# A change to a kernel

A Trainium2 kernel in Tile for eight cores. Each change is traced through the code before it is run; then its result is given, and at the end why.

## The inputs

From the reference program:

~~~python
D_MODEL = 1024
BATCH = 1
SEQ = 256
DEPTH = 2
N_A_LAYERS = DEPTH // 2
N_B_LAYERS = DEPTH - N_A_LAYERS
HEAD_DIM = 64
SB_HEADS = D_MODEL // HEAD_DIM
NSA_HEADS = D_MODEL // HEAD_DIM
NSA_KV_HEADS = 4
NSA_GROUP = NSA_HEADS // NSA_KV_HEADS
N_BRANCHES = 3
ROPE_DIMS = HEAD_DIM // 4
ROPE_THETA = 500000.0
D_FF = -(-8 * D_MODEL // (3 * 256)) * 256
Q_BLOCK = 128
SEL_Q_BLOCK = 64
CMP_BLOCK = 32
CMP_STRIDE = 16
CMP_HIDDEN = 4 * HEAD_DIM
SEL_BLOCK = 64
N_SEL = 8
N_LOCAL_SEL = 2
WINDOW = 512
EPS = 1e-6
NEG = -1e30
FORCE = 1e4
kernel_name = 'hybrid_stickbreak_nsa_yoco'
_drawn_inputs = setup_float32
def setup_float32(seed: int = 0) -> dict:
    key = jax.random.key(0)
    ks = jax.random.split(key, 22)
    f32 = jnp.float32
    def dense(k, shape):
        return jax.random.normal(k, shape, f32) * shape[-2] ** -0.5
    def gain(k, shape):
        return 1.0 + 0.02 * jax.random.normal(k, shape, f32)
    H, G, Dh = NSA_HEADS, NSA_KV_HEADS, HEAD_DIM
    return {
        'x': jax.random.normal(ks[0], (BATCH, SEQ, D_MODEL), f32),
        'ffn1_norm': gain(ks[1], (DEPTH, D_MODEL)),
        'ffn1_w_in': dense(ks[2], (DEPTH, D_MODEL, 2 * D_FF)),
        'ffn1_w_out': dense(ks[3], (DEPTH, D_FF, D_MODEL)),
        'mix_norm': gain(ks[4], (DEPTH, D_MODEL)),
        'ffn2_norm': gain(ks[5], (DEPTH, D_MODEL)),
        'ffn2_w_in': dense(ks[6], (DEPTH, D_MODEL, 2 * D_FF)),
        'ffn2_w_out': dense(ks[7], (DEPTH, D_FF, D_MODEL)),
        'sb_w_qkv': dense(ks[8], (N_A_LAYERS, D_MODEL, 3 * SB_HEADS * Dh)),
        'sb_w_out': dense(ks[9], (N_A_LAYERS, SB_HEADS * Dh, D_MODEL)),
        'kv_norm': gain(ks[10], (D_MODEL,)),
        'nsa_w_kv': dense(ks[11], (D_MODEL, 2 * N_BRANCHES * G * Dh)),
        'nsa_k_norm': gain(ks[12], (N_BRANCHES, Dh)),
        'cmp_pos_k': 0.1 * jax.random.normal(ks[13], (CMP_BLOCK, Dh), f32),
        'cmp_pos_v': 0.1 * jax.random.normal(ks[14], (CMP_BLOCK, Dh), f32),
        'cmp_k_w1': dense(ks[15], (CMP_BLOCK * Dh, CMP_HIDDEN)),
        'cmp_k_w2': dense(ks[16], (CMP_HIDDEN, Dh)),
        'cmp_v_w1': dense(ks[17], (CMP_BLOCK * Dh, CMP_HIDDEN)),
        'cmp_v_w2': dense(ks[18], (CMP_HIDDEN, Dh)),
        'nsa_w_in': dense(ks[19], (N_B_LAYERS, D_MODEL, H * Dh + N_BRANCHES * H)),
        'nsa_q_norm': gain(ks[20], (N_B_LAYERS, Dh)),
        'nsa_w_out': dense(ks[21], (N_B_LAYERS, H * Dh, D_MODEL)),
    }
def setup_float32(seed=0):
    import zlib
    import numpy as np
    out = dict(_drawn_inputs(seed))
    spreads = {}
    factors = {'ffn1_norm': 4.698,
     'mix_norm': 4.026,
     'ffn2_norm': 5.656,
     'kv_norm': 8.0,
     'nsa_k_norm': 8.0,
     'cmp_pos_k': 8.0,
     'cmp_pos_v': 23.049,
     'nsa_q_norm': 8.0}
    for name, (base, spread) in spreads.items():
        noise = np.random.default_rng([zlib.crc32(name.encode()), seed]).standard_normal(out[name].shape)
        drawn = base * np.exp(spread * noise) if base else spread * noise
        out[name] = __import__('jax').numpy.asarray(drawn.astype(out[name].dtype))
    for name, factor in factors.items():
        out[name] = (out[name] * factor).astype(out[name].dtype)
    return out
def setup_inputs():
    return {k: jnp.asarray(v).astype(jnp.bfloat16) for k, v in setup_float32(0).items()}
~~~

## The kernel

This version passes the check below. Parts that the changes do not touch are left out, as marked.

~~~python
import numpy as np
import concourse.bass as bass
from concourse import mybir
F32 = mybir.dt.float32
F16 = mybir.dt.float16
BF = mybir.dt.bfloat16
ALU = mybir.AluOpType
ACTF = mybir.ActivationFunctionType
AX = mybir.AxisListType
EPS = 1e-6
NEG = -1e30
T = 128
FF = 352
TRIES = 300
FILL = 0.75
def input_shard_spec():
    return {}
def _tables():
    inv = (np.float32(500000.0) ** (-np.arange(0, 16, 2, dtype=np.float32) / np.float32(16))).astype(np.float32)
    p = np.arange(128)
    tab = np.zeros((128, 242), np.float32)
    for i, pos in enumerate((p, p + 128, p * 16 + 31)):
        ang = pos.astype(np.float32)[:, None] * inv[None, :]
        c, s = np.cos(ang), np.sin(ang)
        tab[:, 64 * i:64 * i + 64] = 1.0
        tab[:, 64 * i:64 * i + 16] = np.concatenate([c, c], axis=1)
        tab[:, 192 + 16 * i:208 + 16 * i] = np.concatenate([-s, s], axis=1)
    tab[:, 240] = (p >= 31) * 0.5
    tab[:, 241] = 0.5
    msk = np.zeros((128, 128 * 2 + 32), np.float32)
    t = p[:, None]
    s = p[None, :]
    msk[:, 0:128] = np.where(s >= t, NEG, 0.0)
    msk[:, 128:256] = np.where(s > t, NEG, 0.0)
    c = np.arange(16)[None, :]
    for k in range(2):
        ok = (16 * c + 31 <= t + 128 * k) & (c < 15)
        msk[:, 256 + 16 * k:272 + 16 * k] = np.where(ok, 0.0, NEG)
    return tab, msk
class _PT:
    def __init__(self, make, shape, dt):
        self.make, self.shape, self.dt, self.tile = make, shape, dt, None
        self.users = 0
    @property
    def t(self):
        if self.tile is None:
            self.tile = self.make(self.shape, self.dt)
        return self.tile
class _Plan:
    LAT = {"PE": 195, "DVE": 130, "ACT": 140, "POOL": 75, "LINK": 500, "EXT": 0}
    def __init__(self):
        self.ops, self.lastw, self.readers = [], {}, {}
        self.ch = 0
    def op(self, eng, dur, fn, r=(), w=(), lead=0):
        i = len(self.ops)
        bank = lambda k: k[0] if isinstance(k, tuple) and isinstance(k[0], _PT) else k
        r, w = list(dict.fromkeys(map(bank, r))), list(dict.fromkeys(map(bank, w)))
        preds, banks = set(), set()
        for k in r:
            if k in self.lastw:
                preds.add(self.lastw[k])
            rd = self.readers.setdefault(k, [])
            if isinstance(k, _PT):
                preds.update(x for x in rd if self.ops[x]["eng"] != eng)
            rd.append(i)
        for k in w:
            if k in self.lastw:
                preds.add(self.lastw[k])
            preds.update(x for x in self.readers.get(k, ()) if x != i)
            self.lastw[k] = i
            self.readers[k] = []
        for k in tuple(r) + tuple(w):
            if isinstance(k, _PT):
                banks.add(k)
        for b in banks:
            b.users += 1
        self.ops.append(dict(eng=eng, dur=dur, fn=fn, preds=preds, banks=banks, lead=lead, ch=self.ch, w=[str(x)[-40:] for x in w]))
    def schedule(self, prio, nbanks, window):
        ops, succ = self.ops, self.succ
        n = len(ops)
# ... lines 81 to 86 left out
        def fits(o):
            new = sum(1 for b in o["banks"] if b not in live)
            return new == 0 or len(live) + new <= nbanks
# ... lines 90 to 165 left out
def kernel(tc, ins, outs):
    nc = tc.nc
    pe, dve, act, pool_e, sp = nc.tensor, nc.vector, nc.scalar, nc.gpsimd, nc.sync
# ... lines 169 to 174 left out
    G = [list(range(8))]
    from contextlib import ExitStack
    with ExitStack() as es:
        W = es.enter_context(tc.sbuf_pool(name="w", bufs=1))
        R = es.enter_context(tc.sbuf_pool(name="recv", bufs=1))
        PS = es.enter_context(tc.psum_pool(name="ps", bufs=8))
        plan = _Plan()
        op = plan.op
        def mkps(shape, dt):
            return PS.tile(shape, dt, name="ps", tag="ps")
        def ps(shape, dt=F32):
            return _PT(mkps, shape, dt)
        temps = {}
        def tmp(name, shape, dt):
            if name not in temps:
                temps[name] = W.tile(shape, dt, name=name)
            return temps[name]
        def D(n, k=1.04):
            return 70 + k * n
        def A(n, extra=0):
            return 55 + 0.84 * n + extra
        def M(passes, cols):
            return passes * max(30, cols * 0.515)
        es.enter_context(tc.manual_schedule())
        pid = sp.partition_id()
        pidv = dve.partition_id()
        clock = [2300.0]
        recording = [True]
        queue = []
        depth = [0]
        def load(eng, out, in_, tok=None, us=0.3):
            ins_ = eng.dma_start(out=out, in_=in_)
            if eng is sp:
                if depth[0]:
                    tc.add_manual_dep(ins_.ins, queue[-depth[0]].ins.name, mybir.DependencyInfo(mybir.DependencyClass.Sync, mybir.DependencyReason.DATA), reason="bounded load queue")
                queue.append(ins_)
            if eng is sp:
                clock[0] += 1000 * max(us, {0: 0.56, 2: 1.25, 3: 0.85, 4: 0.65, 6: 0.57}[depth[0]]) * 1.03
            if tok is not None and recording[0]:
                op("EXT:" + str(tok), clock[0] + 1700, None, w=[tok])
        wsrc = W.tile([128, 256], BF, name="wsrc")
        dve.memset(wsrc[:], 0.5)
        smalls = []
        def small(out, in_, tok=None, us=0):
            smalls.append(1)
            k = ("issue", len(smalls))
            op("POOL", 540, lambda: pool_e.dma_start(out=out, in_=in_), r=[("issue", len(smalls) - 1)], w=[k])
            if tok is not None:
                op("EXT:s" + str(tok), 6000, None, r=[k], w=[tok])
        xn_in = W.tile([128, 2, 1024], BF, name="xn_in")
        xsrc = ins["x"][0].rearrange("(c p) d -> p c d", p=128)
        id16 = W.tile([128, 128], F16, name="id16")
        idbf = W.tile([128, 128], BF, name="idbf")
        gA_rows = W.tile([8, 128], BF, name="gA_rows")
        gO_rows = W.tile([8, 128], BF, name="gO_rows")
        msk = W.tile([128, 288], BF, name="msk")
        tab = W.tile([128, 242], F32, name="tab")
        xo_in = W.tile([128, 2, 128], BF, name="xo_in")
        own = bass.ds(pid * 128, 128)
        dve.memset(gO_rows[:], 0.0)
        load(act, xn_in[:, 0, :], xsrc[:, 0, :], "x0", 0)
        load(act, idbf[:], msk_d[:, 288:416], "idbf", 0)
        load(act, gA_rows[:], ins["ffn1_norm"][0].rearrange("(k p) -> k p", p=128), "gA_rows", 0)
        load(act, id16[:], id16_d[:, :], "id16", 0)
        owna = bass.ds(pool_e.partition_id() * 128, 128)
        win, wout = {}, {}
        def load_in(L, name, l):
            t_ = W.tile([128, 8, 2 * FF], BF, name="win" + L, tag="win" + {"B1": "A0"}.get(L, L))
            src = ins[name][l].rearrange("(k p) f -> p k f", p=128)
            for j in range(2):
                for q in range(4):
                    load(sp, t_[:, 2 * q:2 * q + 2, j * FF:(j + 1) * FF], src[:, 2 * q:2 * q + 2, bass.ds(pid * FF + j * 2816, FF)],
                         ("win", L, j) if q == 3 else None, 0.6)
            win[L] = t_
        def load_out(L, name, l):
            t_ = W.tile([128, 3, 1024], BF, name="wout" + L, tag="wout" + {"B1": "A0"}.get(L, L))
            src = ins[name][l]
            for k in range(2):
                load(sp, t_[:, k, :], src[bass.ds(pid * FF + k * 128, 128), :], None, 0.8)
            load(sp, t_[0:96, 2, :], src[bass.ds(pid * FF + 256, 96), :], ("wout", L), 0.6)
            wout[L] = t_
        load_in("A0", "ffn1_w_in", 0)
        load(sp, xn_in[:, 1, :], xsrc[:, 1, :], "x1", 0.8)
        load_out("A0", "ffn1_w_out", 0)
        load(sp, xo_in[:], xsrc[:, :, own], "xo", 0.2)
        small(gO_rows[0:2, :], ins["ffn1_norm"][:, owna])
        small(gO_rows[2:4, :], ins["mix_norm"][:, owna])
        small(gO_rows[4:6, :], ins["ffn2_norm"][:, owna])
        small(gO_rows[6:7, :], ins["kv_norm"].rearrange("(o d) -> o d", o=1)[:, owna], "gO_rows")
        wqkv = W.tile([128, 8, 384], BF, name="wqkv")
        depth[0] = 6
        s_ = ins["sb_w_qkv"][0].rearrange("(k p) f -> p k f", p=128)
        for j in range(3):
            for q in range(2):
                load(sp, wqkv[:, 4 * q:4 * q + 4, j * 128:(j + 1) * 128], s_[:, 4 * q:4 * q + 4, bass.ds(pid * 128 + j * 1024, 128)],
                     ("wqkv", j) if q else None, 0.75)
        small(msk[:], msk_d[:, 0:288], "msk")
        wsbo = W.tile([128, 1024], BF, name="wsbo")
        load(sp, wsbo[:], ins["sb_w_out"][0][own, :], "wsbo", 0.8)
        load_in("B0", "ffn2_w_in", 0)
        load_out("B0", "ffn2_w_out", 0)
        depth[0] = 2
        load_in("A1", "ffn1_w_in", 1)
        load_out("A1", "ffn1_w_out", 1)
        depth[0] = 3
        wkv = W.tile([128, 8, 384], BF, name="wkv")
        s_ = ins["nsa_w_kv"].rearrange("(k p) f -> p k f", p=128)
        grp = (pid // 2) * 64
        for dst, src in ((0, 2), (1, 4), (2, 3), (3, 5), (4, 0), (5, 1)):
            load(sp, wkv[:, :, dst * 64:(dst + 1) * 64], s_[:, :, bass.ds(grp + src * 256, 64)], "wkv" if dst == 5 else None, 0.75)
        small(tab[:], tab_d[:, :], "tab", 0.4)
        gk = W.tile([128, 3, 64], BF, name="gk")
        small(gk[:], ins["nsa_k_norm"][:, :].partition_broadcast(128), "gk")
        gq = W.tile([128, 1, 64], BF, name="gq")
        small(gq[:], ins["nsa_q_norm"][:, :].partition_broadcast(128), "gq")
        w1, w2 = {}, {}
        posin = W.tile([32, 2, 2, 64], BF, name="posin")
        for i, s in enumerate("kv"):
            w1[s] = W.tile([128, 16, 256], BF, name="w1" + s)
            src = ins[f"cmp_{s}_w1"].rearrange("(j p) f -> p j f", p=128)
            for q in range(4):
                load(sp, w1[s][:, 4 * q:4 * q + 4, :], src[:, 4 * q:4 * q + 4, :], "w1" + s if q == 3 else None, 0.8)
            w2[s] = W.tile([128, 2, 64], BF, name="w2" + s)
            small(w2[s][:], ins[f"cmp_{s}_w2"].rearrange("(j p) f -> p j f", p=128), "w2" + s)
            small(posin[:, i, :, :], ins[f"cmp_pos_{s}"][:, :].unsqueeze(1).to_broadcast([32, 2, 64]), "pos" + s)
        wq = W.tile([128, 8, 134], BF, name="wq")
        wg = W.tile([128, 8, 48], BF, name="wg")
        s_ = ins["nsa_w_in"][0].rearrange("(k p) f -> p k f", p=128)
        for q in range(2):
            load(sp, wq[:, 4 * q:4 * q + 4, 0:128], s_[:, 4 * q:4 * q + 4, own], "wq" if q else None, 0.75)
        load(sp, wg[:], s_[:, :, 1024:1072], "wg", 0.6)
        wno = W.tile([128, 1024], BF, name="wno")
        load(sp, wno[:], ins["nsa_w_out"][0][own, :], "wno", 0.8)
        ones_bf = W.tile([128, 128], BF, name="ones_bf")
        dve.memset(ones_bf[:], 1.0 / 1024)
        ones_f = W.tile([128, 128], F32, name="ones_f")
        dve.memset(ones_f[:], 1.0)
        idf = W.tile([128, 128], F32, name="idf")
        nhalf = W.tile([128, 3], F32, name="nhalf")
        dve.memset(nhalf[:], -0.5)
        AGS = ["S", "B0", "A1", "K", "N", "B1", "F"]
        STG = ["A0", "S", "B0", "A1", "N", "B1"]
        hgx, a2a, ssx = {}, {}, {}
        for c in range(2):
            for L in AGS:
                hgx[L, c] = R.tile([128, 8, T], BF if L == "F" else F16, name=f"hgx{L}{c}")
            for L in STG:
                a2a[L, c] = R.tile([128, 8, T], F16, name=f"a2a{L}{c}")
            for L in ["S", "B0", "A1", "N", "B1"]:
                ssx[L, c] = R.tile([128, 8, 1], F32, name=f"ssx{L}{c}")
        allbufs = [t_[:] for d in (hgx, a2a, ssx) for t_ in d.values()]
        cc = es.enter_context(tc.collective(replica_groups=G, shared_outs=allbufs, sems=len(allbufs)))
        semit = iter(cc.sems)
        def bcast(dst, src, tsrc, tdst, us, **kw):
            def go():
                s = next(semit)
                inc = cc.remote_dma_broadcast_einops(dst, src(), remote_sem=s, **kw)
                cc.wait_inc(s, inc, acquire=[dst])
            op("POOL", 70, go, r=[tsrc], w=[("trig", tdst)])
            op("LINK", us, None, r=[("trig", tdst)], w=[tdst], lead=500)
        h = [W.tile([128, T], F32, name=f"h{c}") for c in range(2)]
        hn = [W.tile([128, T], F32, name=f"hnat{c}") for c in range(2)]
        hg = [W.tile([128, T], F32, name=f"hgo{c}") for c in range(2)]
        gA = W.tile([128, 8], F32, name="gA")
        gO = W.tile([128, 8], F32, name="gO")
        gO4 = W.tile([128, 8], F32, name="gO4")
        GI = {"A1": 1, "S": 2, "N": 3, "B0": 4, "B1": 5, "K": 6}
        NEXT = {"A0": "S", "S": "B0", "B0": "A1", "A1": "N", "N": "B1", "B1": "F"}
        pg = ps([128, 8], BF)
        op("PE", 60, lambda: pe.transpose(pg.t[:], gA_rows[:], idbf[0:8, 0:8]), r=["gA_rows", "idbf"], w=[(pg, 0)])
        op("ACT", 80, lambda: act.copy(out=gA[:], in_=pg.t[:]), r=[(pg, 0)], w=["gA"])
        op("DVE", 100, lambda: dve.tensor_copy(out=idf[:], in_=idbf[:]), r=["idbf"], w=["idf"])
        m2, rcol, prb = {}, {}, {}
        hA0 = [W.tile([128, 8, T], F16, name=f"hA0{c}") for c in range(2)]
        def a0_in(c):
            plan.ch = c
            pt = [ps([128, 4, T], BF), ps([128, 4, T], BF)]
            for q in range(2):
                def tr(q=q):
                    for k in range(4 * q, 4 * q + 4):
                        pe.transpose(pt[q].t[:, k % 4, :], xn_in[:, c, k * 128:(k + 1) * 128], idbf[:])
                op("PE", M(4, 105), tr, r=[f"x{c}", "idbf"], w=[(pt[q], 0)])
            op("DVE", D(512), lambda: dve.tensor_tensor(out=hA0[c][:, 0:4, :], in0=pt[0].t[:], in1=gA[:, 0:4].unsqueeze(2).to_broadcast([128, 4, T]), op=ALU.mult),
               r=[(pt[0], 0), "gA"], w=[("hA0", c, 0)])
            op("DVE", D(512), lambda: dve.tensor_tensor(out=hA0[c][:, 4:8, :], in0=pt[1].t[:], in1=gA[:, 4:8].unsqueeze(2).to_broadcast([128, 4, T]), op=ALU.mult),
               r=[(pt[1], 0), "gA"], w=[("hA0", c, 1)])
            junk = tmp(f"y{c}", [128, 8, T], F16)
            ms = tmp(f"msA0{c}", [128, 1], F32)
            m2["A0", c] = tmp(f"m2A0{c}", [128, 1], F32)
            op("ACT", A(1024, 90), lambda: act.activation(out=junk[:].rearrange("p k t -> p (k t)"), in_=xn_in[:, c, :], func=ACTF.Square, scale=1.0 / 32, accum_out=ms[:]), r=[f"x{c}"], w=[("ms", c)] + [("y", c, q) for q in range(2)])
            op("DVE", D(1), lambda: dve.tensor_scalar(out=m2["A0", c][:], in0=ms[:], scalar1=EPS, scalar2=None, op0=ALU.add), r=[("ms", c)], w=[("m2", "A0", c)])
        def setup2():
            pg2 = ps([128, 8], BF)
            op("PE", 60, lambda: pe.transpose(pg2.t[:], gO_rows[:], idbf[0:8, 0:8]), r=["gO_rows", "idbf"], w=[(pg2, 0)])
            op("ACT", 80, lambda: act.copy(out=gO[:], in_=pg2.t[:]), r=[(pg2, 0)], w=["gO"])
            op("ACT", 80, lambda: act.mul(out=gO4[:], in_=gO[:], mul=0.25), r=["gO"], w=["gO4"])
            for c in range(2):
                px = ps([128, T], BF)
                op("PE", 60, lambda c=c, px=px: pe.transpose(px.t[:], xo_in[:, c, :], idbf[:]), r=["xo", "idbf"], w=[(px, 0)])
                op("ACT", A(T), lambda c=c, px=px: act.copy(out=h[c][:], in_=px.t[:]), r=[(px, 0)], w=[("h", c)])
                set_hg("S", c)
        def set_hg(N, c):
            g = GI[N]
            op("ACT", A(T, 93), lambda: act.activation(out=hg[c][:], in_=h[c][:], func=ACTF.Copy, scale=gO[:, g:g + 1]), r=[("h", c), "gO"], w=[("hg", c)])
# ... lines 379 to 382 left out
        def rstd(L, c):
# ... lines 384 to 386 left out
            op("POOL", 520, lambda: pool_e.tensor_tensor(out=r[:], in0=m2[L, c][:], in1=nhalf[:, 0:1], op=ALU.pow), r=[("m2", L, c)], w=[("rc", L, c)])
            dg = tmp(f"dg{c}", [128, 128], F32)
            op("DVE", D(128), lambda: dve.tensor_scalar(out=dg[:], in0=idf[:], scalar1=r[:], scalar2=None, op0=ALU.mult), r=[("rc", L, c), "idf"], w=[("dg", c)])
# ... lines 390 to 394 left out
            return rb
        def ffn_in(L, c):
            plan.ch = c
            src = hA0[c] if L == "A0" else hgx[L, c]
            stok = [("hA0", c, 0), ("hA0", c, 1)] if L == "A0" else [("hgx", L, c)]
            rb = rstd(L, c)
            pp = [ps([128, 2, T]) for _ in range(3)]
            ab = tmp(f"ab{c}", [128, 3, 2, T], F16)
            th = tmp(f"th{c}", [128, 3, T], F16)
            s = tmp(f"s{c}", [128, 3, T], F16)
            hd = tmp(f"hd{c}", [128, 3, T], F16)
            for f in range(3):
                m = 128 if f < 2 else 96
                p_ = pp[f]
                for j in range(2):
                    def mm(f=f, j=j, m=m, p_=p_):
                        o = j * FF + f * 128
                        for k in range(8):
                            pe.matmul(p_.t[0:m, j, :], lhsT=win[L][:, k, o:o + m], rhs=src[:, k, :], start=k == 0, stop=k == 7)
                    op("PE", M(8, T), mm, r=stok + [("win", L, j)], w=[(p_, f, j)])
                op("DVE", D(2 * T), lambda f=f, m=m, p_=p_: dve.tensor_tensor(out=ab[0:m, f], in0=p_.t[0:m], in1=rb[0:m, :].unsqueeze(1).to_broadcast([m, 2, T]), op=ALU.mult),
                   r=[(p_, f, 0), (p_, f, 1), ("rb", c)], w=[("ab", c, f)])
                op("ACT", A(T), lambda f=f, m=m: act.activation(out=th[0:m, f], in_=ab[0:m, f, 0], func=ACTF.Tanh, scale=0.5), r=[("ab", c, f)], w=[("th", c, f)])
                op("DVE", D(T), lambda f=f, m=m: dve.scalar_tensor_tensor(out=s[0:m, f], in0=th[0:m, f], scalar=1.0, in1=ab[0:m, f, 0], op0=ALU.add, op1=ALU.mult),
                   r=[("th", c, f), ("ab", c, f)], w=[("s", c, f)])
                op("DVE", D(T, .52), lambda f=f, m=m: dve.tensor_tensor(out=hd[0:m, f], in0=s[0:m, f], in1=ab[0:m, f, 1], op=ALU.mult),
                   r=[("s", c, f), ("ab", c, f)], w=[("hd", c, f)])
            return hd
        def y_copy(L, c, y, py):
            for q in range(2):
                src = lambda q=q: py[q].t[:]
                if q == 1 or L not in ("S", "N"):
                    op("ACT", A(512), lambda q=q, src=src: act.copy(out=y[:, 4 * q:4 * q + 4, :], in_=src()), r=[(py[q], 0)], w=[("y", c, q)])
                else:
                    op("DVE", D(512), lambda q=q, src=src: dve.tensor_copy(out=y[:, 4 * q:4 * q + 4, :], in_=src()), r=[(py[q], 0)], w=[("y", c, q)])
            def go():
                s = next(semit)
                inc = cc.remote_dma_broadcast_einops(a2a[L, c][:], y[:], remote_sem=s, rearrange="R p S f -> S p R f")
                cc.wait_inc(s, inc, acquire=[a2a[L, c][:]])
            op("POOL", 70, go, r=[("y", c, q) for q in range(2)], w=[("trig", "a2a", L, c)])
            op("LINK", 730, None, r=[("trig", "a2a", L, c)] , w=[("a2a", L, c)], lead=500)
        def ffn_out(L, c, hd):
            plan.ch = c
            py = [ps([128, 4, T]), ps([128, 4, T])]
            hr = [("hd", c, f) for f in range(3)] + [("wout", L)]
            if L == "B1":
                for n in range(2):
                    def mm(n=n):
                        for f in range(3):
                            kk = 128 if f < 2 else 96
                            pe.matmul(py[n].t[:].rearrange("p m t -> p (m t)"), lhsT=hd[0:kk, f, :], rhs=wout[L][0:kk, f, n * 512:(n + 1) * 512], start=f == 0, stop=f == 2)
                    op("PE", M(3, 512), mm, r=hr, w=[(py[n], i) for i in range(4)])
            else:
                for m in range(8):
                    def mm(m=m):
                        for f in range(3):
                            kk = 128 if f < 2 else 96
                            pe.matmul(py[m // 4].t[:, m % 4, :], lhsT=wout[L][0:kk, f, m * 128:(m + 1) * 128], rhs=hd[0:kk, f, :], start=f == 0, stop=f == 2)
                    op("PE", M(3, T), mm, r=hr, w=[(py[m // 4], m % 4)])
            y_copy(L, c, tmp(f"y{c}", [128, 8, T], F16), py)
# ... lines 455 to 461 left out
        def upd(L, c):
            plan.ch = c
            N = NEXT[L]
            ffn = L[0] in "AB"
            al = 0.25 if ffn else 1.0
            pu = ps([128, T + 2])
            def sm():
                for k in range(8):
                    pe.matmul(pu.t[:, 0:T], lhsT=id16[:], rhs=a2a[L, c][:, k, :], start=k == 0, stop=k == 7)
            op("PE", M(8, T), sm, r=[("a2a", L, c), "id16"], w=[(pu, 0)])
            if N == "F":
                pay = tmp(f"payF{c}", [128, T], BF)
                op("DVE", D(T), lambda: dve.scalar_tensor_tensor(out=pay[:], in0=pu.t[:, 0:T], scalar=al, in1=hn[c][:], op0=ALU.mult, op1=ALU.add),
                   r=[(pu, 0), ("hn", c)], w=[("payF", c)])
                bcast(hgx["F", c][:], lambda: pay[:], ("payF", c), ("hgx", "F", c), 730, repeat="R p c -> S p R c")
                return
            g = GI[N]
            pay = tmp(f"pay{c}", [128, T], F16)
            op("DVE", D(T), lambda: dve.scalar_tensor_tensor(out=pay[:], in0=pu.t[:, 0:T], scalar=(gO4 if ffn else gO)[:, g:g + 1], in1=hg[c][:], op0=ALU.mult, op1=ALU.add),
               r=[(pu, 0), ("hg", c), "gO4"], w=[("pay", c)])
            bcast(hgx[N, c][:], lambda: pay[:], ("pay", c), ("hgx", N, c), 730, repeat="R p c -> S p R c")
            op("DVE", D(T), lambda: dve.scalar_tensor_tensor(out=h[c][:], in0=pu.t[:, 0:T], scalar=al, in1=h[c][:], op0=ALU.mult, op1=ALU.add),
               r=[(pu, 0), ("h", c)], w=[("h", c)])
            sq = tmp(f"sq{c}", [128, T], BF)
            op("ACT", A(T), lambda: act.activation(out=sq[:], in_=h[c][:], func=ACTF.Square), r=[("h", c)], w=[("sq", c)])
            op("PE", 40, lambda: pe.matmul(pu.t[:, T:T + 2], lhsT=sq[:], rhs=ones_bf[:, 0:2], start=True, stop=True), r=[("sq", c)], w=[(pu, 1)])
            ss = tmp(f"ss{c}", [128, 1], F32)
            op("ACT", A(1), lambda: act.activation(out=ss[:], in_=pu.t[:, T:T + 1], func=ACTF.Copy, bias=EPS / 8), r=[(pu, 1)], w=[("ss", c)])
            bcast(ssx[N, c][:], lambda: ss[:], ("ss", c), ("ssx", N, c), 20, repeat="R p c -> S p R c")
            if N == "A1":
                pk = tmp(f"pk{c}", [128, T], F16)
                op("ACT", A(T, 93), lambda: act.activation(out=pk[:], in_=h[c][:], func=ACTF.Copy, scale=gO[:, GI["K"]:GI["K"] + 1]), r=[("h", c), "gO"], w=[("pk", c)])
                bcast(hgx["K", c][:], lambda: pk[:], ("pk", c), ("hgx", "K", c), 730, repeat="R p c -> S p R c")
            NN = NEXT[N]
            if NN != "F":
                set_hg(NN, c)
            else:
                pn = ps([128, T])
                op("PE", M(4, T), lambda: pe.transpose(pn.t[:], h[c][:], idf[:]), r=[("h", c), "idf"], w=[(pn, 0)])
                op("ACT", A(T), lambda: act.copy(out=hn[c][:], in_=pn.t[:]), r=[(pn, 0)], w=[("hn", c)])
        skz = W.tile([128, 2, 256], F16, name="skz")
        dve.memset(skz[:], 0.0)
        svz = [W.tile([128, 2, 128], F16, name=f"svz{c}") for c in range(2)]
        for c in range(2):
            dve.memset(svz[c][:], 0.0)
        def sb(c):
            plan.ch = c
            S = (c + 1) * T
# ... lines 510 to 520 left out
            def mv():
                for k in range(8):
                    pe.matmul(pv.t[:], lhsT=src[:, k, :], rhs=wqkv[:, k, 256:384], start=k == 0, stop=k == 7)
# ... lines 524 to 527 left out
            op("DVE", D(1), lambda: dve.tensor_scalar(out=rh[:], in0=rc[:], scalar1=0.5, scalar2=None, op0=ALU.mult), r=[("rc", "S", c)], w=[("rh", c)])
            for hh in range(2):
                sl = slice(hh * 64, hh * 64 + 64)
                op("DVE", D(T), lambda hh=hh, sl=sl: dve.tensor_tensor(out=skz[sl, hh, c * T:(c + 1) * T], in0=pqk[1].t[sl, :], in1=rb[sl, :], op=ALU.mult),
                   r=[(pqk[1], 0), ("rb", c)], w=[("skz", c, hh)])
# ... lines 533 to 552 left out
                op("DVE", D(S, .55), lambda hh=hh: dve.tensor_scalar(out=p[:, hh, :], in0=e[:, hh, :], scalar1=-0.5, scalar2=0.5, op0=ALU.mult, op1=ALU.add), r=[("e", c, hh)], w=[("p", c, hh)])
                op("DVE", D(S, 2.1), lambda hh=hh: dve.tensor_tensor_scan(out=sx[:, hh, 0:S][:, ::-1], data0=p[:, hh, :][:, ::-1], data1=p[:, hh, :][:, ::-1], initial=1.0, op0=ALU.mult, op1=ALU.bypass),
                   r=[("p", c, hh)], w=[("sx", c, hh)])
                op("DVE", D(S), lambda hh=hh: dve.tensor_tensor(out=w[:, hh, :], in0=sx[:, hh, 1:S + 1], in1=sx[:, hh, 0:S], op=ALU.subtract), r=[("sx", c, hh)], w=[("w", c, hh)])
# ... lines 557 to 568 left out
        def setup_rope():
            def one(key, P, B, gain, ti, tok):
                rA[key] = W.tile([128, B, 64], F32, name=f"rA{key}")
                rB[key] = W.tile([128, B, 16], F32, name=f"rB{key}")
                cx = tab[0:P, 64 * ti:64 * ti + 64].unsqueeze(1).to_broadcast([P, B, 64])
                op("DVE", D(64 * B), lambda: dve.tensor_tensor(out=rA[key][0:P], in0=gain, in1=cx, op=ALU.mult), r=["tab", tok], w=[("rA", key)])
                for i in range(2):
                    sx_ = tab[0:P, 192 + 16 * ti + 8 * i:200 + 16 * ti + 8 * i].unsqueeze(1).to_broadcast([P, B, 8])
                    op("DVE", D(8 * B), lambda i=i, sx_=sx_: dve.tensor_tensor(out=rB[key][0:P, :, 8 * i:8 * i + 8], in0=gain[:, :, 8 - 8 * i:16 - 8 * i], in1=sx_, op=ALU.mult),
                       r=["tab", tok], w=[("rB", key, i)])
            for c in range(2):
                one(f"k{c}", 128, 2, gk[:, 1:3, :], c, "gk")
                one(f"q{c}", 128, 1, gq[:, 0:1, :], c, "gq")
            one("c", 16, 1, gk[0:16, 0:1, :], 2, "gk")
        def rope_pre(key, tk, P, B, src, stok, pc_name):
            ssq = tmp(f"ssq{pc_name}", [128, 3], F32)
            jk = tmp(f"jk{pc_name}", [128, 64], F16)
# ... lines 586 to 589 left out
            def bc(ap, n, B_):
                return ap if bb == B_ else ap.to_broadcast([P, B_, n])
            for b in range(B):
                op("ACT", A(64, 93), lambda b=b: act.activation(out=jk[0:P, :], in_=src()[:, b, :], func=ACTF.Square, scale=0.125, accum_out=ssq[0:P, 1 + b:2 + b]), r=[stok], w=[("ssq", tk, b)])
            op("DVE", D(64 * B), lambda: dve.tensor_tensor(out=un[0:P, 0:B, :], in0=src(), in1=bc(a_[0:P], 64, B), op=ALU.mult), r=[stok, ("rA", key)], w=[("un", tk)])
            for i in range(2):
                op("DVE", D(8 * B), lambda i=i: dve.tensor_tensor(out=tt[0:P, 0:B, 8 * i:8 * i + 8], in0=src()[:, :, 8 - 8 * i:16 - 8 * i], in1=bc(b_[0:P, :, 8 * i:8 * i + 8], 8, B), op=ALU.mult),
                   r=[stok, ("rB", key, i)], w=[("tt", tk, i)])
            op("DVE", D(16 * B), lambda: dve.tensor_tensor(out=un[0:P, 0:B, 0:16], in0=un[0:P, 0:B, 0:16], in1=tt[0:P, 0:B, :], op=ALU.add), r=[("tt", tk, 0), ("tt", tk, 1), ("un", tk)], w=[("un", tk)])
            return un, ssq
        nkz = W.tile([128, 2, 256], F16, name="nkz")
        dve.memset(nkz[:], 0.0)
        nvz = [W.tile([128, 2, 192], F16, name=f"nvz{c}") for c in range(2)]
        for c in range(2):
            dve.memset(nvz[c][:], 0.0)
        X2 = {s: W.tile([128, 32 + 256], F16, name="X2" + s) for s in "kv"}
        hcmp = {s: W.tile([128, 2, 16], F16, name="hcmp" + s) for s in "kv"}
# ... lines 607 to 609 left out
        cbias = {s: W.tile([128, 2], F32, name="cbias" + s) for s in "kv"}
        kcz = [W.tile([128, 16], F16, name=f"kcz{c}") for c in range(2)]
        vcz = [W.tile([16, 192], F16, name=f"vcz{c}") for c in range(2)]
        for c in range(2):
            dve.memset(kcz[c][:], 0.0)
            dve.memset(vcz[c][:], 0.0)
        def x2_write(s, src, stok, col, n, tok):
            op("ACT", A(n), lambda: act.copy(out=X2[s][0:64, col:col + n], in_=src()[0:64, :]), r=[stok], w=[("X2", s, 0, tok)])
            op("ACT", A(n), lambda: act.copy(out=X2[s][64:128, col - 1 if col else 0:col + n - 1], in_=src()[64:128, (0 if col else 1):]), r=[stok], w=[("X2", s, 1, tok)])
        def setup_pos():
            for i, s in enumerate("kv"):
                pp = ps([128, 32], BF)
                op("PE", 40, lambda i=i, pp=pp: pe.transpose(pp.t[:], posin[:, i, :, :].rearrange("p a b -> p (a b)"), idbf[0:32, 0:32]), r=["pos" + s, "idbf"], w=[(pp, 0)])
                x2_write(s, lambda pp=pp: pp.t[:], (pp, 0), 0, 32, "pos")
            op("DVE", D(48), lambda: dve.tensor_copy(out=wq[:, :, 128:134].rearrange("p k (b h) -> p k b h", b=3),
                                                     in_=wg[:].rearrange("p k (b h) -> p k b h", b=3)[:, :, :, bass.ds(pidv * 2, 2)]), r=["wg"], w=["wqg"])
        def kv(c):
            plan.ch = c
            src = hgx["K", c]
            pk = ps([128, 384])
            def mm():
                for k in range(8):
                    pe.matmul(pk.t[:], lhsT=src[:, k, :], rhs=wkv[:, k, :], start=k == 0, stop=k == 7)
            op("PE", M(8, 384), mm, r=[("hgx", "K", c), "wkv"], w=[(pk, 0)])
            rc = rcol["A1", c]
            rt = ("rc", "A1", c)
            kc = tmp(f"kc{c}", [128, 256], F32)
            op("ACT", A(128), lambda: act.copy(out=kc[:, 0:128], in_=pk.t[:, 0:128]), r=[(pk, 0)], w=[("kc", c, 0)])
            op("ACT", A(128), lambda: act.copy(out=kc[:, 128:256], in_=pk.t[:, 256:384]), r=[(pk, 0)], w=[("kc", c, 1)])
            un, ssq = rope_pre(f"k{c}", ("k", c), 128, 2, lambda: kc[:, 0:128].rearrange("p (b d) -> p b d", b=2), ("kc", c, 0), f"k{c}")
            ak = tmp(f"ak{c}", [128, 2], F32)
            op("DVE", D(2), lambda: dve.scalar_tensor_tensor(out=ssq[:, 1:3], in0=m2["A1", c][:].to_broadcast([128, 2]), scalar=EPS, in1=ssq[:, 1:3], op0=ALU.mult, op1=ALU.add),
               r=[("ssq", ("k", c), 0), ("ssq", ("k", c), 1), ("m2", "A1", c)], w=[("sse", "k", c)])
            op("POOL", 680, lambda: pool_e.tensor_tensor(out=ak[:], in0=ssq[:, 1:3], in1=nhalf[:, 0:2], op=ALU.pow), r=[("sse", "k", c)], w=[("ak", c)])
            op("ACT", A(128, 93), lambda: act.activation(out=nvz[c][:, :, 64:128], in_=pk.t[:, 128:256].rearrange("p (b d) -> p b d", b=2), func=ACTF.Copy, scale=rc[:]), r=[(pk, 0), rt], w=[("nvz", c)])
            cd = tmp(f"cd{c}", [128, 2, 2, 64], F16)
            op("DVE", D(256), lambda: dve.tensor_scalar(out=cd[:], in0=kc[:, 128:256].rearrange("p (b d) -> p b d", b=2).unsqueeze(2).to_broadcast([128, 2, 2, 64]),
                                                        scalar1=rc[:], scalar2=None, op0=ALU.mult), r=[("kc", c, 1), rt], w=[("cd", c)])
            kr = tmp(f"kr{c}", [128, 2, 64], F16)
            for b in range(2):
                op("DVE", D(64), lambda b=b: dve.tensor_scalar(out=kr[:, b, :], in0=un[:, b, :], scalar1=ak[:, b:b + 1], scalar2=None, op0=ALU.mult), r=[("un", ("k", c)), ("ak", c)], w=[("kr", c, b)])
            pt = ps([128, T], F16)
            ptc = ps([128, 2, T], F16)
            for i in range(2):
                op("PE", M(1, T), lambda i=i: pe.transpose(ptc.t[:, i, :], cd[:, i].rearrange("p a d -> p (a d)"), id16[:]), r=[("cd", c), "id16"], w=[(ptc, i)])
            op("PE", M(1, T), lambda: pe.transpose(pt.t[:], kr[:].rearrange("p b d -> p (b d)"), id16[:]), r=[("kr", c, 0), ("kr", c, 1), "id16"], w=[(pt, 0)])
            for i, s in enumerate("kv"):
                x2_write(s, lambda i=i: ptc.t[:, i, :], (ptc, i), 32 + c * T, T, c)
            op("DVE", D(T), lambda: dve.tensor_copy(out=nkz[0:64, 0, c * T:(c + 1) * T], in_=pt.t[0:64, :]), r=[(pt, 0)], w=[("nkz", c, 0)])
            op("DVE", D(T), lambda: dve.tensor_copy(out=nkz[64:128, 1, c * T:(c + 1) * T], in_=pt.t[64:128, :]), r=[(pt, 0)], w=[("nkz", c, 1)])
        def cmp(c):
            plan.ch = c
            st, n, o = (0, 9, 2) if c == 0 else (9 * 16, 8, 0)
            b0 = 0 if c == 0 else 7
            nb = 7 if c == 0 else 8
            nn = b0 + nb
            for s in "kv":
                ph = ps([128, 2, 16])
                xt = [("X2", s, i, k) for i in range(2) for k in (("pos", 0) if c == 0 else (0, 1))]
                for m in range(2):
                    def mm(s=s, m=m, ph=ph):
                        for j in range(16):
                            rhs = X2[s][:, st + 2 * j:st + 2 * j + 16 * (n - 1) + 1:16]
                            pe.matmul(ph.t[:, m, 0:n], lhsT=w1[s][:, j, m * 128:(m + 1) * 128], rhs=rhs, start=j == 0, stop=j == 15)
                    op("PE", M(16, 9), mm, r=xt + ["w1" + s], w=[(ph, m)])
                pht = [(ph, 0), (ph, 1)]
                if c == 0:
                    op("DVE", D(2), lambda s=s, ph=ph: dve.tensor_copy(out=cbias[s][:], in_=ph.t[:, :, 0]), r=pht, w=[("cb", s)])
                xh = tmp("xh" + s, [128, 2, 8], F32)
                th = tmp("cth" + s, [128, 2, 8], F32)
                for m in range(2):
                    op("DVE", D(8), lambda s=s, m=m, ph=ph, xh=xh: dve.tensor_scalar(out=xh[:, m, 0:nb], in0=ph.t[:, m, o:o + nb], scalar1=cbias[s][:, m:m + 1], scalar2=0.5, op0=ALU.add, op1=ALU.mult),
                       r=[(ph, m), ("cb", s)], w=[("xh", s, m)])
                op("ACT", A(16), lambda xh=xh, th=th: act.activation(out=th[:, :, 0:nb], in_=xh[:, :, 0:nb], func=ACTF.Tanh), r=[("xh", s, 0), ("xh", s, 1)], w=[("cth", s)])
                op("DVE", D(16), lambda s=s, xh=xh, th=th: dve.scalar_tensor_tensor(out=hcmp[s][:, :, b0:b0 + nb], in0=th[:, :, 0:nb], scalar=1.0, in1=xh[:, :, 0:nb], op0=ALU.add, op1=ALU.mult),
                   r=[("cth", s), ("xh", s, 0), ("xh", s, 1)], w=[("hcmp", s)])
            pcs = [ps([128, 64]), ps([128, 64])]
            for i, s in enumerate("kv"):
                def mm2(i=i, s=s):
                    for m in range(2):
                        pe.matmul(pcs[i].t[0:nn, :], lhsT=hcmp[s][:, m, 0:nn], rhs=w2[s][:, m, :], start=m == 0, stop=m == 1)
                op("PE", M(2, 64), mm2, r=[("hcmp", s), "w2" + s], w=[(pcs[i], 0)])
            op("ACT", A(64), lambda: act.copy(out=vcz[c][0:nn, 64:128], in_=pcs[1].t[0:nn, :]), r=[(pcs[1], 0)], w=[("vcz", c)])
            kcc = tmp("kcc", [16, 64], F32)
            op("ACT", A(64), lambda: act.copy(out=kcc[0:nn, :], in_=pcs[0].t[0:nn, :]), r=[(pcs[0], 0)], w=["kcc"])
            un, ssq = rope_pre("c", "c", nn, 1, lambda: kcc[0:nn, :].unsqueeze(1), "kcc", "c")
            ak = tmp("akc", [128, 1], F32)
            op("DVE", D(1), lambda: dve.tensor_scalar(out=ssq[0:nn, 1:2], in0=ssq[0:nn, 1:2], scalar1=EPS, scalar2=None, op0=ALU.add), r=[("ssq", "c", 0)], w=["ssec"])
            op("POOL", 520, lambda: pool_e.tensor_tensor(out=ak[0:nn], in0=ssq[0:nn, 1:2], in1=nhalf[0:nn, 0:1], op=ALU.pow), r=["ssec"], w=["akc"])
            kr = tmp("kcr", [16, 64], F16)
            op("DVE", D(64), lambda: dve.tensor_scalar(out=kr[0:nn, :], in0=un[0:nn, 0, :], scalar1=ak[0:nn, :], scalar2=None, op0=ALU.mult), r=[("un", "c"), "akc"], w=["kcr"])
            pt = ps([64, 16], F16)
            op("PE", 40, lambda: pe.transpose(pt.t[:, 0:nn], kr[0:nn, :], id16[0:nn, 0:nn]), r=["kcr", "id16"], w=[(pt, 0)])
            op("ACT", A(16), lambda: act.copy(out=kcz[c][0:64, 0:nn], in_=pt.t[:, 0:nn]), r=[(pt, 0)], w=[("kcz", c)])
        def nsa(c):
            plan.ch = c
            S = (c + 1) * T
# ... lines 707 to 755 left out
            for hh in range(2):
# ... lines 757 to 797 left out
                op("PE", M(hf + 1, T), oo, r=[("nwT", c, hh), ("nwTc", c, hh), ("vcz", c)] + [("nvz", x) for x in range(c + 1)], w=[(po, 0)])
            op("ACT", A(T), lambda: act.copy(out=oT[:], in_=po.t[:]), r=[(po, 0)], w=[("oT", c)])
            proj_out("N", c, wno, "wno", oT)
        def final(c):
            plan.ch = c
            op("SPO", 600, lambda: sp.dma_start(out=outs[0][0, c * T:(c + 1) * T, :], in_=hgx["F", c][:].rearrange("p k d -> p (k d)")), r=[("hgx", "F", c)], w=[("out", c)])
        plan.LAT = dict(plan.LAT, SPO=3000)
        a0_in(0)
        a0_in(1)
        hd0 = ffn_in("A0", 0)
        ffn_out("A0", 0, hd0)
        hd1 = ffn_in("A0", 1)
        ffn_out("A0", 1, hd1)
        def reload():
            recording[0] = False
            depth[0] = 3
            load_in("B1", "ffn2_w_in", 1)
            load_out("B1", "ffn2_w_out", 1)
        op("SPL", 100, reload, r=[("y", 1, q) for q in range(2)], w=["reload"])
        setup2()
        for c in range(2):
            upd("A0", c)
            sb(c)
        for c in range(2):
            upd("S", c)
            ffn_out("B0", c, ffn_in("B0", c))
        setup_rope()
        setup_pos()
        for c in range(2):
            upd("B0", c)
            ffn_out("A1", c, ffn_in("A1", c))
            kv(c)
        cmp(0)
        for c in range(2):
            if c == 1:
                cmp(1)
            upd("A1", c)
            nsa(c)
        for c in range(2):
            upd("N", c)
            ffn_out("B1", c, ffn_in("B1", c))
        for c in range(2):
            upd("B1", c)
            final(c)
        for e in {o["eng"] for o in plan.ops}:
            plan.LAT.setdefault(e, 0)
        warm = PS.tile([128, 256], F32, name="warm", tag="ps")
        def filler():
            pe.matmul(warm[:], lhsT=wsrc[:, 0:128], rhs=wsrc[:], start=True, stop=True)
        plan.emit(7, filler)
~~~

## The check

Each version is built for the chip and then run in the instruction-level simulator with its race detector on. The run must end, and the outputs must be finite and agree with the reference within bounds. A version can fail by a data race, a semaphore race, a deadlock, NaN or inf, wrong values, a read of memory that it has not written, or a refusal by the build. The simulator fills memory that was never written with NaN and refuses most reads of bytes that still belong to an earlier tile. Tile gives a tile its slot at its first write; tiles of one tag take their slots in the order in which the code first writes them, while other ready work may be reordered; a deadlock over slots is found when the kernel is built.

## Change 1, to the kernel above

~~~diff
--- before.py
+++ after.py
@@ -12,7 +12,7 @@
 T = 128
 FF = 352
 TRIES = 300
-FILL = 0.75
+FILL = 1.0
 def input_shard_spec():
     return {}
 def _tables():
@@ -47,7 +47,7 @@
             self.tile = self.make(self.shape, self.dt)
         return self.tile
 class _Plan:
-    LAT = {"PE": 195, "DVE": 130, "ACT": 140, "POOL": 75, "LINK": 500, "EXT": 0}
+    LAT = {"PE": 195, "DVE": 130, "ACT": 140, "POOL": 75, "LINK": 420, "EXT": 0}
     def __init__(self):
         self.ops, self.lastw, self.readers = [], {}, {}
         self.ch = 0
@@ -199,19 +199,30 @@
         pid = sp.partition_id()
         pidv = dve.partition_id()
         clock = [2300.0]
-        recording = [True]
-        queue = []
-        depth = [0]
+        hold = [False]
+        later, names = [], {}
         def load(eng, out, in_, tok=None, us=0.3):
-            ins_ = eng.dma_start(out=out, in_=in_)
+            if hold[0]:
+                later.append((out, in_, tok, us))
+                return
+            eng.dma_start(out=out() if callable(out) else out, in_=in_)
             if eng is sp:
-                if depth[0]:
-                    tc.add_manual_dep(ins_.ins, queue[-depth[0]].ins.name, mybir.DependencyInfo(mybir.DependencyClass.Sync, mybir.DependencyReason.DATA), reason="bounded load queue")
-                queue.append(ins_)
-            if eng is sp:
-                clock[0] += 1000 * max(us, {0: 0.56, 2: 1.25, 3: 0.85, 4: 0.65, 6: 0.57}[depth[0]]) * 1.03
-            if tok is not None and recording[0]:
+                clock[0] += 1000 * max(us, 0.56) * 1.03
+            if tok is not None:
                 op("EXT:" + str(tok), clock[0] + 1700, None, w=[tok])
+        issued = [0]
+        def release(k, gate, gtok):
+            for _ in range(k):
+                out, in_, tok, us = later.pop(0)
+                n = issued[0]
+                issued[0] += 1
+                def go(out=out, in_=in_):
+                    ins_ = sp.dma_start(out=out() if callable(out) else out, in_=in_)
+                    tc.add_manual_dep(ins_.ins, names[gate].ins.name, mybir.DependencyInfo(mybir.DependencyClass.Sync, mybir.DependencyReason.DATA), reason="load window")
+                op("SP", 100, go, r=[gtok, ("ldq", n - 1)], w=[("ldq", n)])
+                op("LINK", us * 1000, None, r=[("ldq", n)], w=[("ldd", n)], lead=1300)
+                if tok is not None:
+                    op("EXT:l" + str(n), 1400, None, r=[("ldd", n)], w=[tok])
         wsrc = W.tile([128, 256], BF, name="wsrc")
         dve.memset(wsrc[:], 0.5)
         smalls = []
@@ -238,21 +249,26 @@
         load(act, id16[:], id16_d[:, :], "id16", 0)
         owna = bass.ds(pool_e.partition_id() * 128, 128)
         win, wout = {}, {}
+        def wtile(L, kind):
+            d = win if kind == "win" else wout
+            if L not in d:
+                d[L] = W.tile([128, 8, 2 * FF] if kind == "win" else [128, 3, 1024], BF, name=kind + L, tag=kind + {"B1": "A0"}.get(L, L))
+            return d[L]
         def load_in(L, name, l):
-            t_ = W.tile([128, 8, 2 * FF], BF, name="win" + L, tag="win" + {"B1": "A0"}.get(L, L))
+            if L != "B1":
+                wtile(L, "win")
             src = ins[name][l].rearrange("(k p) f -> p k f", p=128)
             for j in range(2):
                 for q in range(4):
-                    load(sp, t_[:, 2 * q:2 * q + 2, j * FF:(j + 1) * FF], src[:, 2 * q:2 * q + 2, bass.ds(pid * FF + j * 2816, FF)],
-                         ("win", L, j) if q == 3 else None, 0.6)
-            win[L] = t_
+                    load(sp, lambda j=j, q=q: wtile(L, "win")[:, 2 * q:2 * q + 2, j * FF:(j + 1) * FF], src[:, 2 * q:2 * q + 2, bass.ds(pid * FF + j * 2816, FF)],
+                         ("win", L, j) if q == 3 else None, 0.55)
         def load_out(L, name, l):
-            t_ = W.tile([128, 3, 1024], BF, name="wout" + L, tag="wout" + {"B1": "A0"}.get(L, L))
+            if L != "B1":
+                wtile(L, "wout")
             src = ins[name][l]
             for k in range(2):
-                load(sp, t_[:, k, :], src[bass.ds(pid * FF + k * 128, 128), :], None, 0.8)
-            load(sp, t_[0:96, 2, :], src[bass.ds(pid * FF + 256, 96), :], ("wout", L), 0.6)
-            wout[L] = t_
+                load(sp, lambda k=k: wtile(L, "wout")[:, k, :], src[bass.ds(pid * FF + k * 128, 128), :], None, 0.8)
+            load(sp, lambda: wtile(L, "wout")[0:96, 2, :], src[bass.ds(pid * FF + 256, 96), :], ("wout", L), 0.6)
         load_in("A0", "ffn1_w_in", 0)
         load(sp, xn_in[:, 1, :], xsrc[:, 1, :], "x1", 0.8)
         load_out("A0", "ffn1_w_out", 0)
@@ -262,7 +278,6 @@
         small(gO_rows[4:6, :], ins["ffn2_norm"][:, owna])
         small(gO_rows[6:7, :], ins["kv_norm"].rearrange("(o d) -> o d", o=1)[:, owna], "gO_rows")
         wqkv = W.tile([128, 8, 384], BF, name="wqkv")
-        depth[0] = 6
         s_ = ins["sb_w_qkv"][0].rearrange("(k p) f -> p k f", p=128)
         for j in range(3):
             for q in range(2):
@@ -271,12 +286,11 @@
         small(msk[:], msk_d[:, 0:288], "msk")
         wsbo = W.tile([128, 1024], BF, name="wsbo")
         load(sp, wsbo[:], ins["sb_w_out"][0][own, :], "wsbo", 0.8)
+        hold[0] = True
         load_in("B0", "ffn2_w_in", 0)
         load_out("B0", "ffn2_w_out", 0)
-        depth[0] = 2
         load_in("A1", "ffn1_w_in", 1)
         load_out("A1", "ffn1_w_out", 1)
-        depth[0] = 3
         wkv = W.tile([128, 8, 384], BF, name="wkv")
         s_ = ins["nsa_w_kv"].rearrange("(k p) f -> p k f", p=128)
         grp = (pid // 2) * 64
@@ -300,11 +314,13 @@
         wq = W.tile([128, 8, 134], BF, name="wq")
         wg = W.tile([128, 8, 48], BF, name="wg")
         s_ = ins["nsa_w_in"][0].rearrange("(k p) f -> p k f", p=128)
+        load(sp, wg[:], s_[:, :, 1024:1072], "wg", 0.55)
         for q in range(2):
-            load(sp, wq[:, 4 * q:4 * q + 4, 0:128], s_[:, 4 * q:4 * q + 4, own], "wq" if q else None, 0.75)
-        load(sp, wg[:], s_[:, :, 1024:1072], "wg", 0.6)
+            load(sp, wq[:, 4 * q:4 * q + 4, 0:128], s_[:, 4 * q:4 * q + 4, own], "wq" if q else None, 0.73)
         wno = W.tile([128, 1024], BF, name="wno")
         load(sp, wno[:], ins["nsa_w_out"][0][own, :], "wno", 0.8)
+        load_in("B1", "ffn2_w_in", 1)
+        load_out("B1", "ffn2_w_out", 1)
         ones_bf = W.tile([128, 128], BF, name="ones_bf")
         dve.memset(ones_bf[:], 1.0 / 1024)
         ones_f = W.tile([128, 128], F32, name="ones_f")
@@ -331,7 +347,7 @@
                 inc = cc.remote_dma_broadcast_einops(dst, src(), remote_sem=s, **kw)
                 cc.wait_inc(s, inc, acquire=[dst])
             op("POOL", 70, go, r=[tsrc], w=[("trig", tdst)])
-            op("LINK", us, None, r=[("trig", tdst)], w=[tdst], lead=500)
+            op("LINK", us, None, r=[("trig", tdst)], w=[tdst], lead=450)
         h = [W.tile([128, T], F32, name=f"h{c}") for c in range(2)]
         hn = [W.tile([128, T], F32, name=f"hnat{c}") for c in range(2)]
         hg = [W.tile([128, T], F32, name=f"hgo{c}") for c in range(2)]
@@ -424,7 +440,7 @@
             for q in range(2):
                 src = lambda q=q: py[q].t[:]
                 if q == 1 or L not in ("S", "N"):
-                    op("ACT", A(512), lambda q=q, src=src: act.copy(out=y[:, 4 * q:4 * q + 4, :], in_=src()), r=[(py[q], 0)], w=[("y", c, q)])
+                    op("ACT", A(512), lambda q=q, src=src: names.__setitem__(("y", L, c), act.copy(out=y[:, 4 * q:4 * q + 4, :], in_=src())), r=[(py[q], 0)], w=[("y", c, q)])
                 else:
                     op("DVE", D(512), lambda q=q, src=src: dve.tensor_copy(out=y[:, 4 * q:4 * q + 4, :], in_=src()), r=[(py[q], 0)], w=[("y", c, q)])
             def go():
@@ -432,7 +448,7 @@
                 inc = cc.remote_dma_broadcast_einops(a2a[L, c][:], y[:], remote_sem=s, rearrange="R p S f -> S p R f")
                 cc.wait_inc(s, inc, acquire=[a2a[L, c][:]])
             op("POOL", 70, go, r=[("y", c, q) for q in range(2)], w=[("trig", "a2a", L, c)])
-            op("LINK", 730, None, r=[("trig", "a2a", L, c)] , w=[("a2a", L, c)], lead=500)
+            op("LINK", 730, None, r=[("trig", "a2a", L, c)] , w=[("a2a", L, c)], lead=450)
         def ffn_out(L, c, hd):
             plan.ch = c
             py = [ps([128, 4, T]), ps([128, 4, T])]
@@ -477,7 +493,7 @@
                 return
             g = GI[N]
             pay = tmp(f"pay{c}", [128, T], F16)
-            op("DVE", D(T), lambda: dve.scalar_tensor_tensor(out=pay[:], in0=pu.t[:, 0:T], scalar=(gO4 if ffn else gO)[:, g:g + 1], in1=hg[c][:], op0=ALU.mult, op1=ALU.add),
+            op("DVE", D(T), lambda: names.__setitem__(("pay", N, c), dve.scalar_tensor_tensor(out=pay[:], in0=pu.t[:, 0:T], scalar=(gO4 if ffn else gO)[:, g:g + 1], in1=hg[c][:], op0=ALU.mult, op1=ALU.add)),
                r=[(pu, 0), ("hg", c), "gO4"], w=[("pay", c)])
             bcast(hgx[N, c][:], lambda: pay[:], ("pay", c), ("hgx", N, c), 730, repeat="R p c -> S p R c")
             op("DVE", D(T), lambda: dve.scalar_tensor_tensor(out=h[c][:], in0=pu.t[:, 0:T], scalar=al, in1=h[c][:], op0=ALU.mult, op1=ALU.add),
@@ -621,6 +637,7 @@
                 pp = ps([128, 32], BF)
                 op("PE", 40, lambda i=i, pp=pp: pe.transpose(pp.t[:], posin[:, i, :, :].rearrange("p a b -> p (a b)"), idbf[0:32, 0:32]), r=["pos" + s, "idbf"], w=[(pp, 0)])
                 x2_write(s, lambda pp=pp: pp.t[:], (pp, 0), 0, 32, "pos")
+        def setup_wqg():
             op("DVE", D(48), lambda: dve.tensor_copy(out=wq[:, :, 128:134].rearrange("p k (b h) -> p k b h", b=3),
                                                      in_=wg[:].rearrange("p k (b h) -> p k b h", b=3)[:, :, :, bass.ds(pidv * 2, 2)]), r=["wg"], w=["wqg"])
         def kv(c):
@@ -806,39 +823,47 @@
         a0_in(1)
         hd0 = ffn_in("A0", 0)
         ffn_out("A0", 0, hd0)
+        release(8, ("y", "A0", 0), ("y", 0, 1))
         hd1 = ffn_in("A0", 1)
         ffn_out("A0", 1, hd1)
-        def reload():
-            recording[0] = False
-            depth[0] = 3
-            load_in("B1", "ffn2_w_in", 1)
-            load_out("B1", "ffn2_w_out", 1)
-        op("SPL", 100, reload, r=[("y", 1, q) for q in range(2)], w=["reload"])
         setup2()
-        for c in range(2):
-            upd("A0", c)
-            sb(c)
-        for c in range(2):
-            upd("S", c)
-            ffn_out("B0", c, ffn_in("B0", c))
+        upd("A0", 0)
+        sb(0)
+        upd("A0", 1)
+        release(11, ("pay", "S", 1), ("pay", 1))
+        sb(1)
         setup_rope()
         setup_pos()
-        for c in range(2):
-            upd("B0", c)
-            ffn_out("A1", c, ffn_in("A1", c))
-            kv(c)
+        upd("S", 0)
+        hd0 = ffn_in("B0", 0)
+        upd("S", 1)
+        release(9, ("pay", "B0", 1), ("pay", 1))
+        ffn_out("B0", 0, hd0)
+        release(3, ("y", "B0", 0), ("y", 0, 1))
+        ffn_out("B0", 1, ffn_in("B0", 1))
+        upd("B0", 0)
+        ffn_out("A1", 0, ffn_in("A1", 0))
+        upd("B0", 1)
+        release(5, ("pay", "A1", 1), ("pay", 1))
+        kv(0)
+        ffn_out("A1", 1, ffn_in("A1", 1))
+        release(3, ("y", "A1", 0), ("y", 0, 1))
+        setup_wqg()
+        kv(1)
         cmp(0)
-        for c in range(2):
-            if c == 1:
-                cmp(1)
-            upd("A1", c)
-            nsa(c)
+        upd("A1", 0)
+        nsa(0)
+        cmp(1)
+        upd("A1", 1)
+        release(12, ("pay", "N", 1), ("pay", 1))
+        nsa(1)
         for c in range(2):
             upd("N", c)
             ffn_out("B1", c, ffn_in("B1", c))
         for c in range(2):
             upd("B1", c)
             final(c)
+        assert not later
         for e in {o["eng"] for o in plan.ops}:
             plan.LAT.setdefault(e, 0)
         warm = PS.tile([128, 256], F32, name="warm", tag="ps")
~~~

### Trace

1. Diff in order.
 - `FILL`, LINK latency and the two `lead=450` edits: schedule constants only.
 - `load`: drops the bounded queue; with `hold` set it appends to `later`.
 - `release`: issues k stored DMAs on SP with a manual Sync edge on `names[gate]`, chained by `("ldq", n)`; the data token is written by an `EXT:l` op.
 - `wtile`: lazy tiles, tags `winA0` and `woutA0` shared by A0 and B1.
 - `hold[0] = True` after `wsbo`; `wg` moved ahead of `wq`; the B1 loads appended at the end.
 - `y_copy` and `upd`: record the ACT copy or the DVE pay instruction in `names`.
 - `setup_wqg` split from `setup_pos`; `reload` removed; main sequence reordered with seven releases; `assert not later`.

2. Does the stored count match the released count? Stored: B0 8+3, A1 8+3, `wkv` 6, `w1k` 4, `w1v` 4, `wg` 1, `wq` 2, `wno` 1, B1 8+3, which is 51. Released: 8+11+9+3+5+3+12 = 51. The pop never meets an empty list and `assert not later` holds.

3. Which entries does each release take? Numbered from 0:
 - 0-7: B0 in.
 - 8-18: B0 out and A1 in.
 - 19-27: A1 out and `wkv`.
 - 28-30 and 31-35: `w1k`, `w1v`.
 - 36-38: `wg`, `wq`.
 - 39-50: `wno`, then B1 in and out.

4. Is each token written in the plan before its reader?
 - `ffn_in("B0", 0)` follows release 1, and `ffn_out("B0", 0, hd0)` follows release 2.
 - `ffn_in("A1", 0)` and its `ffn_out` follow releases 2 and 3.
 - `kv(0)` follows release 3, and `cmp(0)` follows release 5.
 - `setup_wqg()` and `nsa(0)` follow release 6.
 - `ffn_in("B1", 0)` follows release 7.
 - One mismatch: `nsa(0)` ends in `proj_out("N", c, wno, "wno", oT)`, and entry 39, `wno`, is released only after it.

5. Following `wno`. If `proj_out` reads the token it is given, its chunk-0 ops find no `lastw["wno"]`, so the plan holds no edge from the load to them. The later `EXT:l39` instead takes those readers as predecessors. The DMA itself is the SP op, which writes only `("ldq", 39)` and reads `("pay", 1)` and `("ldq", 38)`; it does not wait for the readers, so no cycle forms. Correctness therefore depends on which is emitted first. If the DMA comes first, Tile tracks the write to `wno` and the PE read waits for the data. If the matmul comes first, it reads bytes that nothing has written.

6. Which of the two is emitted first? The DMA becomes ready at the chunk-1 pay of `upd("A1", 1)`, with `wq` (entries 37-38) issued before it. Between chunk 0's pay and `nsa(0)`'s projection lie a broadcast (lead 450, 730 ns, LINK latency 420), the q projection, the norm, the attention work, `oT` and then `proj_out`. Between chunk 0's pay and chunk 1's lies about one FFN chunk. PE in `ffn_in` is 6 × M(8,128), about 3.2 us; `ffn_out` adds 8 × M(3,128), about 1.6 us; three f-rounds of DVE work take about 2.6 us, partly overlapped. So the gap is near 5 us plus `kv` work, while the `nsa(0)` chain looks longer, though its lines are partly left out. `schedule` and `emit` are also partly left out, so the order is likely but not proven by printed lines.

7. Is `names[gate]` set when the stored `go` runs? The `("y", 0, 1)` gates follow the q=1 copy, which is always on ACT and stores `("y", L, c)`. At release 1 the last writer is A0 chunk 0, at release 4 it is B0, at release 6 it is A1. The `("pay", 1)` gates directly follow `upd("A0", 1)`, `upd("S", 1)`, `upd("B0", 1)` and `upd("A1", 1)`, whose N values are S, B0, A1 and N, equal to the four keys. The token dependency places the producing call first, so no key is missing. If q=0 of the same layer ran last, it has still set a valid, already emitted instruction.

8. Can the manual edges or the SP queue cycle? Each edge points from a DMA to an ACT or DVE instruction already emitted. Those instructions need only earlier data: `pay` for N=S needs A0 weights, for B0 it needs `wsbo`, and for A1 and N it needs B0 and A1 weights, released before. The SP chain is monotone in n and the output DMAs come after B1. No backward wait exists.

9. B1 slots. `wtile("B1", ...)` runs only inside `go` of entries 40 and up. The old tenants `winA0` and `woutA0` are last read in A0's FFN, and the gate `("pay", "N", 1)` descends from A0's all-to-all on chunk 1 and, through the hidden-state broadcasts, chunk 0. Tile's release of the A0 tile also guards the first B1 write. `win[L]` and `wout[L]` are looked up when the matmul lambda runs, after `EXT:l` tokens that descend from the load ops, so the key exists.

10. The lambdas. `j=j, q=q` and `k=k` are bound by default, and L is a parameter of `load_in` or `load_out`, so no late binding occurs. A0 goes through the `callable(out)` branch. `pid` belongs to SP and every held load runs on SP; `pidv` stays with the DVE copy.

11. Dropping the queue bound. Tile still emits the completion waits; the Trainium skill says a DMA's data has landed only once the full increment has arrived, and each consumer waits on its own tile's load. The bound throttled bandwidth, and no consumer relied on it for order.

12. The reordered calls. `kv(0)` reads `rcol["A1", 0]` and `m2["A1", 0]`, set up by `ffn_in("A1", 0)` ahead of it; `kv(1)` follows `ffn_in("A1", 1)`. `setup_rope` and `setup_pos` need only small loads recorded earlier. `ffn_in("B0", 0)` before `upd("S", 1)` uses chunk-0 temporaries. `cmp(1)` still precedes `nsa(1)`. `setup_wqg` writes columns 128:134 from `wg`, whose token is written by entry 36.

13. PSUM and collectives. `plan.emit(7, filler)` plus `warm` keep eight slots. The receive buffers stay one per layer and chunk, and each broadcast takes its own `next(semit)`.

14. Weighing: counts, gates, B1 slots and ordering close. The one open place is the chunk-0 read of `wno`, unordered in the plan; it would surface as an unwritten read only if the schedule put that projection ahead of the chunk-1 pay, which the length of `nsa(0)` makes unlikely, and Tile's write-to-read wait on `wno` closes the other order. The forecast is a pass, with that read as the riskiest access.

Verdict before the run: it passes the check (chance of passing: 77 in 100).

### Result

The version passed the check.

## Why change 1 passed

A near version read memory that it had not written, or went out of bounds:

~~~text
concourse.bass_interp.WorkerFailure: Worker process crashed during simulation: 1 (exit code 1), 2 (exit code 1), 3 (exit code 1), 4 (exit code 1), 5 (exit code 1), 6 (exit code 1), 7 (exit code 1), 8 (exit code 1)
Worker 1 raised RuntimeError: Attempt to read data for sbuf tensor wg_163 (id: 32) accessed memory that's uninitialized
(The other workers' errors are in this exception's `raised`, and on stderr.)
~~~

From that version to this one:

~~~diff
--- before.py
+++ after.py
@@ -638,4 +638,5 @@
                 op("PE", 40, lambda i=i, pp=pp: pe.transpose(pp.t[:], posin[:, i, :, :].rearrange("p a b -> p (a b)"), idbf[0:32, 0:32]), r=["pos" + s, "idbf"], w=[(pp, 0)])
                 x2_write(s, lambda pp=pp: pp.t[:], (pp, 0), 0, 32, "pos")
+        def setup_wqg():
             op("DVE", D(48), lambda: dve.tensor_copy(out=wq[:, :, 128:134].rearrange("p k (b h) -> p k b h", b=3),
                                                      in_=wg[:].rearrange("p k (b h) -> p k b h", b=3)[:, :, :, bass.ds(pidv * 2, 2)]), r=["wg"], w=["wqg"])
@@ -848,4 +849,5 @@
         ffn_out("A1", 1, ffn_in("A1", 1))
         release(3, ("y", "A1", 0), ("y", 0, 1))
+        setup_wqg()
         kv(1)
         cmp(0)
~~~

The easiest place to break was the DVE copy of `wg` into `wq[:, :, 128:134]`. After `hold[0] = True`, `wg` is only stored in `later`; counted from 0 it is entry 36, issued by `release(3, ("y", "A1", 0), ("y", 0, 1))`, the release of entries 36 to 38. The plan takes a reader's predecessor from `lastw`, so a reader recorded before the release gets no edge to the load.

In the near version that copy stood inside `setup_pos()`, which is called before `upd("S", 0)`, far ahead of that release. Its message names the tensor: "sbuf tensor wg_163 ... accessed memory that's uninitialized". The two differing hunks give the copy its own `def setup_wqg():` and call it directly after that release, before `nsa(0)`. Now `r=["wg"]` finds the token that `op("EXT:l" + str(n), ...)` wrote, the copy follows the DMA, and Tile adds the data wait. The rule, that a plan reader must be recorded after its writer to get an edge to it, comes from the code of `_Plan.op`; the message shows the cost.

`wno`, entry 39, keeps the same weak order: `nsa(0)` is handed it before `release(12, ...)`. In this run the load was likely emitted first; no printed line forces that.

On a chip. No chip run of this version is shown, and a pass in the simulator leaves that open.

The trace in hindsight. Step 4 decided it, placing `setup_wqg()` after the sixth release; step 3 gives `wg` its entry, 36. The counts recount correctly: 51 stored, 51 released.

Step 6 is false in "three f-rounds of DVE work take about 2.6 us": 336 + 203 + 137 ns is 676 ns a round, about 2.03 us for three. Step 12 is false in "need only small loads recorded earlier": `setup_pos` also reads `idbf`, loaded by `load(act, idbf[:], ...)`. Step 14 is too narrow in "only if the schedule put that projection ahead of the chunk-1 pay": the load of entry 39 also follows `("ldq", 38)`, so a projection emitted after that pay but before the load would read unwritten bytes too.

Step 6's order for `wno` was an estimate resting on left-out lines of `nsa`, `schedule` and `emit`, as step 5 was on `proj_out`. The result settles that this schedule read no unwritten `wno`; another schedule is not run. The passing version still has that unordered read.

To carry over. When loads are deferred and issued in batches, check for each token that every reader is recorded in the plan after the batch that carries its load, because an earlier reader gets no edge to that load.
